# A change to a kernel

A Trainium2 kernel in Tile for eight cores. Each change is traced through the code before it is run; then its result is given, and at the end why.

## The inputs

From the reference program:

~~~python
D_MODEL = 1024
BATCH = 1
SEQ = 256
DEPTH = 1
HGRN_HEADS = 8
HGRN_DK = D_MODEL // HGRN_HEADS
HGRN_DV = D_MODEL // HGRN_HEADS
HGRN_CHUNK = 64
MOBA_HEADS = 8
MOBA_HD = D_MODEL // MOBA_HEADS
MOBA_BLOCK = 256
MOBA_TOPK = 3
MOBA_QCHUNK = 16
ROPE_THETA = 10000.0
D_FF = ((8 * D_MODEL + 3 * 256 - 1) // (3 * 256)) * 256
N_PROJ = 2 * HGRN_HEADS * HGRN_DK + 2 * HGRN_HEADS * HGRN_DV + 3 * MOBA_HEADS * MOBA_HD + 2 * D_MODEL
DN_ALPHA = (2.0 * DEPTH) ** 0.25
DN_BETA = (8.0 * DEPTH) ** -0.25
LN_EPS = 1e-5
RMS_EPS = 1e-6
kernel_name = 'hybrid_hgrn2_moba_deepnorm'
_drawn_inputs = setup_float32
def setup_float32(seed: int = 0) -> dict:
    key = jax.random.key(0)
    ks = jax.random.split(key, 16)
    def nrm(k, shape, scale):
        return jax.random.normal(k, shape, jnp.float32) * scale
    d_a = HGRN_HEADS * HGRN_DV
    d_b = MOBA_HEADS * MOBA_HD
    return {
        'x': nrm(ks[0], (BATCH, SEQ, D_MODEL), 1.0),
        'w_in': nrm(ks[1], (DEPTH, D_MODEL, N_PROJ), D_MODEL ** -0.5),
        'lb_logits': nrm(ks[2], (DEPTH + 1, HGRN_HEADS * HGRN_DK), 0.1),
        'hgrn_norm_w': 1.0 + nrm(ks[3], (DEPTH, d_a), 0.02),
        'w_branch_a': nrm(ks[4], (DEPTH, d_a, D_MODEL), d_a ** -0.5),
        'w_branch_b': nrm(ks[5], (DEPTH, d_b, D_MODEL), d_b ** -0.5),
        'b_gate': nrm(ks[6], (DEPTH, 2 * D_MODEL), 0.1),
        'w_out': nrm(ks[7], (DEPTH, D_MODEL, D_MODEL), D_MODEL ** -0.5 * DN_BETA),
        'ln1_w': 1.0 + nrm(ks[8], (DEPTH, D_MODEL), 0.02),
        'ln1_b': nrm(ks[9], (DEPTH, D_MODEL), 0.02),
        'w_ffn_in': nrm(ks[10], (DEPTH, D_MODEL, 2 * D_FF), D_MODEL ** -0.5),
        'w_ffn_down': nrm(ks[11], (DEPTH, D_FF, D_MODEL), D_FF ** -0.5 * DN_BETA),
        'ln2_w': 1.0 + nrm(ks[12], (DEPTH, D_MODEL), 0.02),
        'ln2_b': nrm(ks[13], (DEPTH, D_MODEL), 0.02),
    }
def setup_float32(seed=0):
    import zlib
    import numpy as np
    out = dict(_drawn_inputs(seed))
    spreads = {}
    factors = {'lb_logits': 8.0,
     'hgrn_norm_w': 24.97,
     'b_gate': 7.994,
     'ln1_w': 2.88,
     'ln1_b': 2.726,
     'ln2_w': 24.012,
     'ln2_b': 22.881,
     'w_branch_b': 3.19}
    for name, (base, spread) in spreads.items():
        noise = np.random.default_rng([zlib.crc32(name.encode()), seed]).standard_normal(out[name].shape)
        drawn = base * np.exp(spread * noise) if base else spread * noise
        out[name] = jnp.asarray(drawn.astype(out[name].dtype))
    for name, factor in factors.items():
        out[name] = (out[name] * factor).astype(out[name].dtype)
    return out
def setup_inputs():
    return {k: jnp.asarray(v).astype(jnp.bfloat16) for k, v in setup_float32(0).items()}
~~~

## The kernel

This version passes the check below.

~~~python
import numpy as np
import ml_dtypes
import concourse.bass as bass
import concourse.tile as tile
from concourse import mybir
from concourse.replica_groups import get_hbm_peer
BF = mybir.dt.bfloat16
F32 = mybir.dt.float32
A = mybir.AluOpType
AF = mybir.ActivationFunctionType
AX8 = ("core_a", "core_b", "hbm")
GROUP = [list(range(8))]
D = 1024
S = 256
NK = 8
FF = 2816
FC = FF // 8
ALPHA = 2.0 ** 0.25
LN_EPS = 1e-5
RMS_EPS = 1e-6
SCALE = 128 ** -0.5
LB_MIN = 5e-5
def input_shard_spec():
    return {
        "lb_logits": (None, AX8),
        "hgrn_norm_w": (None, AX8),
        "w_branch_a": (None, None, AX8),
        "w_branch_b": (None, None, AX8),
        "w_out": (None, None, AX8),
        "w_ffn_down": (None, AX8, None),
    }
def _rope_tables():
    half = 64
    inv = 10000.0 ** (-np.arange(half, dtype=np.float64) / half)
    ang = np.arange(S, dtype=np.float64)[None, :] * inv[:, None]
    c, s = np.cos(ang), np.sin(ang)
    t = np.concatenate([np.concatenate([c, c], 0), np.concatenate([-s, s], 0)], 1) * 128 ** -0.25
    return t.astype(ml_dtypes.bfloat16)
def _block_ones():
    i = np.arange(128) // 8
    return (i[:, None] == i[None, :]).astype(np.float32) / 1024
def kernel(tc: tile.TileContext, ins: dict, outs: list) -> None:
    nc = tc.nc
    V, SC, P, T, SY = nc.vector, nc.scalar, nc.gpsimd, nc.tensor, nc.sync
    out = outs[0]
    rope_d = nc.inline_tensor(_rope_tables(), name="rope_tab")
    bo_d = nc.inline_tensor(_block_ones(), name="blk_ones")
    with tc.sbuf_pool(name="sb", bufs=1) as sb, tc.psum_pool(name="ps", bufs=7) as pp, \
            tc.psum_pool(name="wp", bufs=1) as wpool:
        def tl(shape, dt, name):
            return sb.tile(shape, dt, name=name)
        def ps(name, dt=F32):
            n = 512 if dt == F32 else 1024
            return pp.tile([128, n], dt, name=name, tag="ps")
        xn = tl([128, 2, D], BF, "xn")
        xsrc = ins["x"][0].rearrange("(a p) d -> p a d", p=128)
        vrow = tl([32, 128], BF, "vrow")
        lrow = tl([2, 128], BF, "lrow")
        wz = tl([128, 512], BF, "wz")
        V.memset(vrow[:], 0.0)
        V.memset(wz[:], 0.0)
        SY.dma_start(out=lrow[:], in_=ins["lb_logits"][:, :])
        for a in range(2):
            SC.dma_start(out=xn[:, a, :], in_=xsrc[:, a, :])
        pid = SY.partition_id()
        pid_p = P.partition_id()
        wr = ins["w_in"][0].rearrange("(k p) n -> p k n", p=128)
        G_HQ, G_HF, G_HI, G_HG, G_MQ, G_MK, G_MV, G_GA, G_GB = range(9)
        wt = {}
        pair, odd = (pid >> 1).with_bounds(max_val=3), pid & 1
        def load_group(g):
            t = tl([128, NK, 128], BF, f"w{g}")
            SY.dma_start(out=t[:], in_=wr[:, :, bass.ds(pid * 128 + g * 1024, 128)])
            wt[g] = t
        def load_pair(g0, g1):
            t = tl([128, NK, 256], BF, f"w{g0}")
            SY.dma_start(out=t[:], in_=wr[:, :, bass.ds(pair * 256 + odd * ((g1 - g0) * 1024) + g0 * 1024, 256)])
            wt[g0] = t
        load_group(G_HF)
        load_group(G_HQ)
        rope = tl([128, 2, S], BF, "rope")
        load_pair(G_MQ, G_MK)
        load_pair(G_HI, G_MV)
        SY.dma_start(out=rope[:], in_=rope_d[:, :].rearrange("p (c t) -> p c t", c=2))
        load_group(G_HG)
        SY.dma_start(out=vrow[0:8, :], in_=ins["ln1_w"][0].rearrange("(r c) -> r c", c=128))
        SY.dma_start(out=vrow[8:16, :], in_=ins["ln1_b"][0].rearrange("(r c) -> r c", c=128))
        SY.dma_start(out=vrow[16:17, :], in_=ins["hgrn_norm_w"][:, :])
        SY.dma_start(out=vrow[17:19, :],
                     in_=ins["b_gate"][0, bass.ds(pair * 256 + odd * 1024, 256)].rearrange("(a n) -> a n", a=2))
        SY.dma_start(out=vrow[21:22, :], in_=ins["ln1_w"][:, bass.ds(pid * 128, 128)])
        SY.dma_start(out=vrow[22:23, :], in_=ins["ln1_b"][:, bass.ds(pid * 128, 128)])
        load_pair(G_GA, G_GB)
        wb = {}
        def load_w(nm, gate):
            t = tl([128, NK, 128], BF, nm + "_t")
            if gate:
                gate(t[0:1, 0, 0:1])
            SY.dma_start(out=t[:], in_=ins[nm][0].rearrange("(p k) n -> p k n", k=NK))
            wb[nm] = t
        def v_gate(ap):
            V.memset(ap, 0.0)
        def load_branch():
            load_w("w_branch_a", v_gate)
            load_w("w_branch_b", v_gate)
        def load_out():
            load_w("w_out", lambda ap: SC.activation(ap, wz[0:1, 0:1], AF.Copy))
        wfi = tl([128, NK, 2, FC], BF, "wfi")
        wfd = tl([128, 3, D], BF, "wfd")
        bo = tl([128, 128], F32, "bo")
        lnv = tl([128, 4, 128], BF, "lnv")
        wfsrc = ins["w_ffn_in"][0].rearrange("(k p) n -> p k n", p=128)
        def load_wfi(k, n, eng=V):
            if eng is V:
                V.memset(wfi[0:1, k:k + n, 0, 0:1], 0.0)
            else:
                SC.activation(wfi[0:1, k:k + n, 0, 0:1], wz[0:1, 0:n].unsqueeze(2), AF.Copy)
            for i in range(k, k + n):
                SY.dma_start(out=wfi[:, i], in_=wfsrc[:, i, :].rearrange("p (j f) -> p j f", j=2)
                             [:, :, bass.ds(pid * FC, FC)])
        def load_wfd():
            V.memset(wfd[0:1, 0, 0:1], 0.0)
            SY.dma_start(out=wfd[:, 0:2, :], in_=ins["w_ffn_down"][0, 0:256].rearrange("(k p) n -> p k n", p=128))
            V.memset(wfd[0:1, 2, 0:1], 0.0)
            SY.dma_start(out=wfd[0:96, 2, :], in_=ins["w_ffn_down"][0, 256:352])
        def load_tail():
            V.memset(bo[0:1, 0:1], 0.0)
            SY.dma_start(out=bo[:], in_=bo_d[:, :])
            for i, nm in enumerate(("ln1_w", "ln1_b", "ln2_w", "ln2_b")):
                v = ins[nm][0].rearrange("(j c) -> j c", c=128)
                V.memset(lnv[0:1, i, 0:1], 0.0)
                SY.dma_start(out=lnv[:, i, :], in_=v.unsqueeze(0).broadcast_to([16, 8, 128]))
        ident = tl([128, 128], BF, "ident")
        P.memset(ident[:], 1.0)
        P.affine_select(out=ident[:], in_=ident[:], compare_op=A.is_equal, fill=0.0, base=0,
                        pattern=[[-1, 128]], channel_multiplier=1)
        mneg = tl([128, 128], BF, "mneg")
        P.memset(mneg[:], 0.0)
        P.affine_select(out=mneg[:], in_=mneg[:], compare_op=A.is_ge, fill=-30000.0, base=0,
                        pattern=[[-1, 128]], channel_multiplier=1)
        m01 = tl([128, 128], BF, "m01")
        P.memset(m01[:], 1.0)
        P.affine_select(out=m01[:], in_=m01[:], compare_op=A.is_ge, fill=0.0, base=0,
                        pattern=[[1, 128]], channel_multiplier=-1)
        zrow = wz[0:1, 0:128]
        cst = tl([128, 8], F32, "cst")
        P.memset(cst[:, 0:1], 0.0)
        P.memset(cst[:, 1:2], LN_EPS)
        P.memset(cst[:, 2:3], -0.5)
        P.memset(cst[:, 3:4], RMS_EPS)
        P.memset(cst[:, 4:5], 40.0)
        eps3 = tl([128, 3], F32, "eps3")
        P.memset(eps3[:], 0.0)
        P.memset(eps3[:, 1:2], LN_EPS * 128)
        H = range(2)
        yaA = [tl([128, NK, 128], BF, f"yaA{h}") for h in H]
        ybA = [tl([128, NK, 128], BF, f"ybA{h}") for h in H]
        gA = [tl([128, NK, 128], BF, f"gA{h}") for h in H]
        rA = [tl([128, NK, 128], BF, f"rA{h}") for h in H]
        stA = [tl([128, NK, 3], F32, f"stA{h}") for h in H]
        rO = [tl([128, 128], BF, f"rO{h}") for h in H]
        pA = [tl([128, NK, 128], BF, f"pA{h}") for h in H]
        oA = [tl([128, D], BF, f"oA{h}") for h in H]
        QK, HV, GG = [tl([128, 2, S], BF, n) for n in ("QK", "HV", "GG")]
        shared = [t[:] for l in ((QK, HV, GG), yaA, ybA, gA, rA, stA, rO, pA, oA) for t in l]
        with tc.collective(replica_groups=GROUP, shared_outs=shared, sems=21) as cc:
            sems = list(cc.sems)
            def bcast(i, dst, src, **kw):
                inc = cc.remote_dma_broadcast_einops(dst, src, remote_sem=sems[i], local_sem=sems[20], **kw)
                cc.wait_inc(sems[20], nc.gpsimd.remote_dma_broadcast_local_sem_inc, acquire_for_writing=[src])
                cc.wait_inc(sems[i], inc, acquire=[dst])
            ET = mybir.EngineType
            def swap(i, dst, src):
                for arm in tc.SwitchCoreId([ET.Pool], n=128):
                    e = arm.logical % 2
                    peer = get_hbm_peer(arm.pa)
                    to = ((0x00ff, 1 - e, peer.peer_routing_id, peer.peer_pid),
                          (0xff00, e, arm.pa.rid, arm.pa.pnc))
                    cc.remote_dma_fused(
                        [bass.RemoteDMATransfer(
                            dma_engine_mask=m, srcs=[bass.Src(src[:, a, :])],
                            dsts=[bass.Dst(dst[:, e, :], rid=rid, pnc=pnc, write_sem=sems[i].sem)])
                            for m, a, rid, pnc in to], local_sem=sems[20])
                    cc.wait_inc(sems[20], 16, acquire_for_writing=[src[:]])
                cc.wait_inc(sems[i], 16, acquire=[dst[:]])
            man = tc.manual_schedule(engines={ET.PE, ET.Activation, ET.DVE, ET.Pool})
            man.__enter__()
            SC.preload_act_table_set("natural_log_exp_and_others")
            wps = wpool.tile([128, 512], F32, name="wps")
            def warm(n):
                for _ in range(n):
                    T.matmul(wps[:, 0:512], wz[:, 0:128], wz[:], start=True, stop=True)
            warm(6)
            xT = tl([128, NK, S], BF, "xT")
            for a in range(2):
                for q in range(2):
                    pt = ps(f"xt{a}{q}", BF)
                    for i in range(4):
                        k = 4 * q + i
                        T.transpose(pt[:, 128 * i:128 * (i + 1)], xn[:, a, 128 * k:128 * (k + 1)], ident[:])
                    dst = xT[:, 4 * q:4 * q + 4, 128 * a:128 * (a + 1)]
                    src = pt[:, 0:512].rearrange("p (k t) -> p k t", k=4)
                    if q == 0:
                        V.tensor_copy(dst, src)
                    else:
                        SC.activation(dst, src, AF.Copy)
            def projT(g, name, a=0):
                p = ps(name)
                for k in range(NK):
                    T.matmul(p[:, 0:S], wt[g][:, k, 128 * a:128 * (a + 1)], xT[:, k, :],
                             start=(k == 0), stop=(k == NK - 1))
                return p
            def projN(g, name, n=128):
                p = ps(name)
                for h in H:
                    for k in range(NK):
                        T.matmul(p[:, n * h:n * (h + 1)], xT[:, k, 128 * h:128 * (h + 1)], wt[g][:, k, :],
                                 start=(k == 0), stop=(k == NK - 1))
                return p
            pl = ps("pl", BF)
            T.transpose(pl[:, 0:2], lrow[:], ident[0:2, 0:2])
            lcol = tl([128, 2], F32, "lcol")
            V.tensor_copy(lcol[:], pl[:, 0:2])
            lt = tl([128, 8], F32, "lt")
            LD, LE, LP, LB, LBF, L1M = [slice(i, i + 1) for i in range(6)]
            V.tensor_tensor(lt[:, LD], lcol[:, 1:2], lcol[:, 0:1], A.subtract)
            V.tensor_scalar(lt[:, LD], lt[:, LD], 40.0, -40.0, A.min, A.max)
            SC.activation(lt[:, LE], lt[:, LD], AF.Exp)
            SC.activation(lt[:, LP], lt[:, LE], AF.Ln, bias=1.0)
            SC.activation(lt[:, LB], lt[:, LP], AF.Exp, scale=-1.0)
            p_hf = projT(G_HF, "p_hf")
            zc = tl([128, S], F32, "zc")
            V.tensor_scalar(zc[:], p_hf[:, 0:S], -40.0, None, A.max)
            V.tensor_scalar(lt[:, LBF], lt[:, LB], LB_MIN, None, A.max)
            V.tensor_tensor(lt[:, L1M], lt[:, LD], lt[:, LP], A.subtract)
            Ez = tl([128, S], F32, "Ez")
            SC.activation(Ez[:], zc[:], AF.Exp, scale=-1.0)
            l2 = tl([128, S], F32, "l2")
            SC.activation(l2[:], Ez[:], AF.Ln, scale=lt[:, LBF], bias=1.0)
            l1 = tl([128, S], F32, "l1")
            SC.activation(l1[:], Ez[:], AF.Ln, bias=1.0)
            warm(2)
            p_hq = projT(G_HQ, "p_hq")
            warm(2)
            qc = tl([128, S], F32, "qc")
            V.tensor_scalar(qc[:], p_hq[:, 0:S], -40.0, None, A.max)
            Eq = tl([128, S], F32, "Eq")
            SC.activation(Eq[:], qc[:], AF.Exp, scale=-1.0)
            G = tl([128, S], F32, "G")
            V.tensor_tensor_scan(G[:], l2[:], l1[:], 0.0, A.add, A.subtract)
            w1 = tl([128, S], F32, "w1")
            P.tensor_tensor(w1[:], zc[:], l1[:], A.add)
            lq = tl([128, S], F32, "lq")
            SC.activation(lq[:], Eq[:], AF.Ln, bias=1.0)
            Gv = G[:].rearrange("p (b s) -> p b s", s=16)
            aC = tl([128, S], F32, "aC")
            aCv = aC[:].rearrange("p (b s) -> p b s", s=16)
            V.tensor_tensor(aCv, Gv, Gv[:, :, 7:8].broadcast_to([128, 16, 16]), A.subtract)
            Mc = Gv[:, :, 7]
            ca = tl([128, 56], F32, "ca")
            M2 = Mc.rearrange("p (m u) -> p m u", u=2)
            M4 = Mc.rearrange("p (m u) -> p m u", u=4)
            M8 = Mc.rearrange("p (m u) -> p m u", u=8)
            c4 = lambda o: ca[:, o:o + 8].rearrange("p (m u) -> p m u", u=2)
            c8 = lambda o: ca[:, o:o + 8].rearrange("p (m u) -> p m u", u=4)
            kg = tl([128, S], F32, "kg")
            V.tensor_tensor(kg[:], w1[:], aC[:], A.add)
            aq = tl([128, S], F32, "aq")
            V.tensor_tensor(aq[:], aC[:], lq[:], A.subtract)
            P.tensor_tensor(ca[:, 0:8], M2[:, :, 1], M2[:, :, 0], A.subtract)
            P.tensor_tensor(c8(32), M8[:, :, 4:8], M8[:, :, 3:4].broadcast_to([128, 2, 4]), A.subtract)
            P.tensor_tensor(ca[:, 40:48], Mc[:, 7:8].broadcast_to([128, 8]), Mc[:, 0:8], A.subtract)
            P.tensor_tensor(ca[:, 48:56], Mc[:, 8:16], Mc[:, 7:8].broadcast_to([128, 8]), A.subtract)
            V.tensor_tensor(c4(8), M4[:, :, 1:2].broadcast_to([128, 4, 2]), M4[:, :, 0:2], A.subtract)
            V.tensor_tensor(c4(16), M4[:, :, 2:4], M4[:, :, 1:2].broadcast_to([128, 4, 2]), A.subtract)
            V.tensor_tensor(c8(24), M8[:, :, 3:4].broadcast_to([128, 2, 4]), M8[:, :, 0:4], A.subtract)
            qkr = tl([128, 2, S], BF, "qkr")
            p_qk = [projT(G_MQ, f"p_qk{a}", a) for a in range(2)]
            sw = tl([128, 2, S], BF, "sw")
            t0, t1 = [tl([128, 2, S], BF, f"qk_{i}") for i in range(2)]
            def rope_swap(a):
                p = p_qk[a][:, 0:S]
                SC.activation(sw[64:128, a, :], p[0:64, :], AF.Copy)
                SC.activation(sw[0:64, a, :], p[64:128, :], AF.Copy)
            def rope_t0(a):
                V.tensor_tensor(t0[:, a, :], p_qk[a][:, 0:S], rope[:, 0, :], A.mult)
            def rope_t1(a):
                V.tensor_tensor(t1[:, a, :], sw[:, a, :], rope[:, 1, :], A.mult)
            def rope_add(a):
                V.tensor_tensor(qkr[:, a, :], t0[:, a, :], t1[:, a, :], A.add)
            rope_swap(0)
            KC = tl([128, S], BF, "KC")
            SC.activation(KC[:], kg[:], AF.Exp, scale=-1.0, bias=lt[:, L1M])
            cf = tl([128, 56], F32, "cf")
            SC.activation(cf[:], ca[:], AF.Exp)
            eq = tl([128, S], F32, "eq")
            SC.activation(eq[:], aq[:], AF.Exp)
            rope_t0(0)
            rope_t0(1)
            rope_swap(1)
            rope_t1(0)
            QC = tl([128, S], BF, "QC")
            V.tensor_tensor(QC[:], p_hq[:, 0:S], eq[:], A.mult)
            rope_add(0)
            rope_t1(1)
            KB = tl([128, 8, 2, 16], BF, "KB")
            KC2 = KC[:].rearrange("p (m u s) -> p m u s", u=2, s=16)
            V.tensor_copy(KB[:, :, 1, :], KC2[:, :, 1, :])
            rope_add(1)
            load_branch()
            def lvl(src, b, first, off, name, eng=V):
                n = 128 // b
                u = b // 16
                t = tl([128, n, u, 16], BF, name)
                sv = src[:].rearrange("p (m w u s) -> p m w u s", w=2, u=u, s=16)
                eng.tensor_tensor(t[:], sv[:, :, 0 if first else 1],
                                  cf[:, off:off + n * u].rearrange("p (m u) -> p m u", u=u)
                                  .unsqueeze(3).broadcast_to([128, n, u, 16]), A.mult)
                return t[:].rearrange("p m u s -> p (m u s)")
            K64 = lvl(KC, 64, True, 24, "K64", P)
            K32 = lvl(KC, 32, True, 8, "K32", P)
            K128 = lvl(KC, 128, True, 40, "K128", P)
            Q64 = lvl(QC, 64, False, 32, "Q64", P)
            swap(17, QK, qkr)
            qr, kr = QK[:, 0, :], QK[:, 1, :]
            V.tensor_tensor(KB[:, :, 0, :], KC2[:, :, 0, :],
                            cf[:, 0:8].unsqueeze(2).broadcast_to([128, 8, 16]), A.mult)
            Q32 = lvl(QC, 32, False, 16, "Q32")
            Q128 = lvl(QC, 128, False, 48, "Q128", P)
            KBf = KB[:].rearrange("p m u s -> p m (u s)")
            hvl = tl([128, 2, S], BF, "hvl")
            p_hv = projN(G_HI, "p_hv", 256)
            for h in H:
                SC.activation(hvl[:, :, 128 * h:128 * (h + 1)],
                              p_hv[:, S * h:S * (h + 1)].rearrange("p (a c) -> p a c", a=2), AF.Copy)
            swap(18, HV, hvl)
            load_out()
            load_wfi(0, 3, SC)
            hv, mv = [HV[:, j, :].rearrange("p (h c) -> p h c", h=2) for j in range(2)]
            def hgrn_scores(h):
                a_ps = ps(f"a{h}")
                T.matmul(a_ps[:, 0:128], zrow, zrow, start=True, stop=False)
                for b in range(4):
                    m = 4 * h + b
                    t0 = 128 * h + 32 * b
                    T.matmul(a_ps[32 * b:32 * b + 16, 32 * b:32 * b + 16], KC[:, t0:t0 + 16], QC[:, t0:t0 + 16],
                             start=False, stop=False)
                    T.matmul(a_ps[32 * b:32 * b + 32, 32 * b + 16:32 * b + 32], KBf[:, m, :],
                             QC[:, t0 + 16:t0 + 32], start=False, stop=False)
                for b in range(2):
                    o = 32 * (2 * h + b)
                    T.matmul(a_ps[64 * b:64 * b + 32, 64 * b + 32:64 * b + 64], K32[:, o:o + 32], Q32[:, o:o + 32],
                             start=False, stop=False)
                T.matmul(a_ps[0:64, 64:128], K64[:, 64 * h:64 * h + 64], Q64[:, 64 * h:64 * h + 64],
                         start=False, stop=False)
                T.matmul(a_ps[:, 0:128], zrow, zrow, start=False, stop=True)
                return a_ps
            def hgrn_mask(h, a_ps):
                aT = tl([128, 128], BF, f"aT{h}")
                V.tensor_tensor(aT[:], a_ps[:, 0:128], m01[:], A.mult)
                return aT
            def hgrn_mm(h, aT, aT2):
                o_ps = ps(f"o{h}")
                if h:
                    T.matmul(o_ps[:, 0:128], aT2[:], hv[:, 0, :], start=True, stop=False)
                T.matmul(o_ps[:, 0:128], aT[:], hv[:, h, :], start=(h == 0), stop=True)
                return o_ps
            def hgrn_sq(h, o_ps):
                st = tl([128, 4], F32, f"rst{h}")
                sq = tl([128, 128], BF, f"rsq{h}")
                SC.activation(sq[:], o_ps[:, 0:128], AF.Square, scale=128 ** -0.5, accum_out=st[:, 0:1])
                return st
            def hgrn_y(h, o_ps, st):
                y = tl([128, 128], BF, f"ya{h}")
                V.scalar_tensor_tensor(y[:], o_ps[:, 0:128], st[:, 1:2], hgs[:, 128 * h:128 * (h + 1)],
                                       A.mult, A.mult)
                return y
            def hgrn_send(h, y):
                yt = ps(f"yt{h}", BF)
                T.transpose(yt[:, 0:128], y[:], ident[:])
                yT = tl([128, 128], BF, f"yaT{h}")
                V.tensor_scalar(yT[:], yt[:, 0:128], vcol[:, 16:17], None, A.mult)
                bcast(2 * h + 1, yaA[h][:], yT[:], repeat="R (a k) t -> S (R a) k t", sizes=dict(k=8))
            def att_scores(h):
                n = 128 * (h + 1)
                s_ps = ps(f"s{h}")
                T.matmul(s_ps[:, 0:n], qr[:, 128 * h:128 * (h + 1)], kr[:, 0:n], start=True, stop=False)
                T.matmul(s_ps[:, n - 128:n], ident[:], mneg[:], start=False, stop=True)
                return s_ps
            def att_max(h, s_ps):
                sm = tl([128, 4], F32, f"sm{h}")
                V.reduce_max(sm[:, 0:1], s_ps[:, 0:128 * (h + 1)], axis=mybir.AxisListType.X, negate=True)
                return sm
            def att_exp(h, s_ps, sm):
                n = 128 * (h + 1)
                pr = tl([128, n], BF, f"pr{h}")
                SC.activation(pr[:], s_ps[:, 0:n], AF.Exp, bias=sm[:, 0:1], accum_out=sm[:, 2:3])
                return pr, sm
            def att_norm(h, pr, sm):
                n = 128 * (h + 1)
                pn = tl([128, n], BF, f"pn{h}")
                V.tensor_scalar(pn[:], pr[:], sm[:, 3:4], None, A.mult)
                return pn
            def att_tr(h, pn):
                n = 128 * (h + 1)
                pt = ps(f"pt{h}", BF)
                for j in range(h + 1):
                    T.transpose(pt[:, 128 * j:128 * (j + 1)], pn[:, 128 * j:128 * (j + 1)], ident[:])
                pT = tl([128, n], BF, f"pT{h}")
                V.tensor_copy(pT[:], pt[:, 0:n])
                return pT
            y_ps = [None, None]
            def att_mm(h, pT):
                y_ps[h] = ps(f"yb{h}")
                for j in range(h + 1):
                    T.matmul(y_ps[h][:, 0:128], mv[:, j, :], pT[:, 128 * j:128 * (j + 1)],
                             start=(j == 0), stop=(j == h))
            def att_send(h):
                yT = tl([128, 128], BF, f"ybT{h}")
                V.tensor_copy(yT[:], y_ps[h][:, 0:128])
                bcast(2 * h, ybA[h][:], yT[:], repeat="R (a k) t -> S (R a) k t", sizes=dict(k=8))
            p_hg = projN(G_HG, "p_hg")
            hgt = [tl([128, S], F32, f"hg{i}") for i in range(5)]
            SC.activation(hgt[0][:], p_hg[:, 0:S], AF.Relu, bias=cst[:, 4:5])
            s0 = att_scores(0)
            s1 = att_scores(1)
            pv = ps("pv", BF)
            T.transpose(pv[:, 0:32], vrow[:], ident[0:32, 0:32])
            sm0 = att_max(0, s0)
            SC.activation(hgt[1][:], hgt[0][:], AF.Exp, scale=-1.0, bias=cst[:, 4:5])
            a0 = hgrn_scores(0)
            e0 = att_exp(0, s0, sm0)
            sm1 = att_max(1, s1)
            a1 = hgrn_scores(1)
            SC.activation(hgt[2][:], hgt[1][:], AF.Ln, bias=1.0)
            aT0 = hgrn_mask(0, a0)
            a2 = ps("a2")
            T.matmul(a2[:, 0:128], K128, Q128, start=True, stop=True)
            e1 = att_exp(1, s1, sm1)
            o0 = hgrn_mm(0, aT0, None)
            hgs = hgt[4]
            p_g = [ps(f"p_g{a}") for a in range(2)]
            def gate_mm(a, k0, k1):
                for k in range(k0, k1):
                    T.matmul(p_g[a][:, 0:S], wt[G_GA][:, k, 128 * a:128 * (a + 1)], xT[:, k, :],
                             start=(k == 0), stop=(k == NK - 1))
            gate_mm(0, 0, 4)
            vcol = tl([128, 32], F32, "vcol")
            V.tensor_copy(vcol[:], pv[:, 0:32])
            vh = tl([128, 8], F32, "vh")
            P.tensor_scalar(vh[:, 0:6], vcol[:, 16:22], 0.5, None, A.mult)
            V.reciprocal(e0[1][:, 3:4], e0[1][:, 2:3])
            aT1 = hgrn_mask(1, a1)
            pn0 = att_norm(0, *e0)
            aT2 = tl([128, 128], BF, "aT2")
            V.tensor_copy(aT2[:], a2[:, 0:128])
            rsq0 = hgrn_sq(0, o0)
            SC.activation(hgt[3][:], hgt[2][:], AF.Exp, scale=-1.0)
            SC.activation(rsq0[:, 2:3], rsq0[:, 0:1], AF.Ln, bias=cst[:, 3:4])
            pT0 = att_tr(0, pn0)
            o1 = hgrn_mm(1, aT1, aT2)
            gate_mm(0, 4, 8)
            rsq1 = hgrn_sq(1, o1)
            SC.activation(rsq0[:, 1:2], rsq0[:, 2:3], AF.Exp, scale=-0.5)
            SC.preload_act_table_set("silu_and_others")
            V.reciprocal(e1[1][:, 3:4], e1[1][:, 2:3])
            pn1 = att_norm(1, *e1)
            V.tensor_tensor(hgs[:], p_hg[:, 0:S], hgt[3][:], A.mult)
            xoa = tl([128, 2, 128], F32, "xoa")
            P.tensor_scalar(xoa[:], xn[:, :, bass.ds(pid_p * 128, 128)], ALPHA, None, A.mult)
            att_mm(0, pT0)
            att_send(0)
            P.tensor_scalar(rsq1[:, 2:3], rsq1[:, 0:1], RMS_EPS, None, A.add)
            P.tensor_tensor(rsq1[:, 1:2], rsq1[:, 2:3], cst[:, 2:3], A.pow)
            gate_mm(1, 0, 4)
            y0 = hgrn_y(0, o0, rsq0)
            pT1 = att_tr(1, pn1)
            gate_mm(1, 4, 5)
            hgrn_send(0, y0)
            gate_mm(1, 5, 8)
            att_mm(1, pT1)
            y1 = hgrn_y(1, o1, rsq1)
            ggl = tl([128, 2, S], BF, "ggl")
            for a in range(2):
                SC.activation(ggl[:, a, :], p_g[a][:, 0:S], AF.Tanh, scale=0.5, bias=vh[:, 1 + a:2 + a])
            SC.preload_act_table_set("natural_log_exp_and_others")
            swap(19, GG, ggl)
            att_send(1)
            hgrn_send(1, y1)
            def merge(h):
                ts = slice(128 * h, 128 * (h + 1))
                m = []
                for j, w, y in ((1, wb["w_branch_b"], ybA[h]), (0, wb["w_branch_a"], yaA[h])):
                    z = ps(f"z{j}{h}")
                    for k in range(NK):
                        T.matmul(z[:, 0:128], w[:, k, :], y[:, k, :], start=(k == 0), stop=(k == NK - 1))
                    t = tl([128, 128], BF, f"m{j}{h}")
                    V.scalar_tensor_tensor(t[:], GG[:, j, ts], 1.0, z[:, 0:128], A.add, A.mult)
                    m.append(t)
                g = tl([128, 128], BF, f"g{h}")
                V.tensor_tensor(g[:], m[0][:], m[1][:], A.add)
                bcast(4 + h, gA[h][:], g[:], repeat="R (a k) t -> S (R a) k t", sizes=dict(k=8))
            wo = wb["w_out"]
            rN = [tl([128, 128], BF, f"rN{h}") for h in H]
            def mix(h):
                rn = ps(f"rn{h}")
                for k in range(NK):
                    T.matmul(rn[:, 0:128], gA[h][:, k, :], wo[:, k, :], start=(k == 0), stop=(k == NK - 1))
                st = tl([128, 3], F32, f"pst{h}")
                V.scalar_tensor_tensor(rN[h][:], rn[:, 0:128], 0.5, xoa[:, h, :], A.mult, A.add,
                                       accum_out=st[:, 0:1])
                return st
            def mix_sq(h, st):
                sq = tl([128, 128], BF, f"rnsq{h}")
                V.scalar_tensor_tensor(sq[:], rN[h][:], 1.0, rN[h][:], A.mult, A.mult, accum_out=st[:, 1:2])
                V.tensor_scalar(st[:, 2:3], st[:, 0:1], -1.0 / D, None, A.mult)
                bcast(8 + h, stA[h][:], st[:], repeat="R p f -> S p R f")
            def ln1_red(h):
                o = tl([128, 8], F32, f"ln1{h}")
                V.tensor_reduce(o[:, 0:3], stA[h][:].rearrange("p r f -> p f r"), axis=mybir.AxisListType.X, op=A.add)
                return o
            def ln1_stats(h, o):
                V.scalar_tensor_tensor(o[:, 3:4], o[:, 0:1], o[:, 2:3], o[:, 1:2], A.mult, A.add)
                SC.activation(o[:, 4:5], o[:, 3:4], AF.Ln, scale=1.0 / D, bias=cst[:, 1:2])
                SC.activation(o[:, 5:6], o[:, 4:5], AF.Exp, scale=-0.5)
                return o[:, 2:3], o[:, 5:6]
            def center(eng, dst, src, o):
                eng.tensor_scalar(dst, src, *o, A.add, A.mult)
            xh = [tl([128, 128], BF, f"xh{h}") for h in H]
            def send_own(h):
                bcast(10 + h, rO[h][:], xh[h][:], rearrange="R (S p) c -> S (p R) c")
            def ffn_mm(h, x, k0, k1, hp=None):
                hp = hp or [ps(f"h{j}{h}") for j in range(2)]
                for k in range(k0, k1):
                    for j in range(2):
                        T.matmul(hp[j][:, 0:FC], x[:, k, :], wfi[:, k, j, :], start=(k == 0), stop=(k == NK - 1))
                return hp
            def ffn_act(h, hp):
                s = tl([128, FC], BF, f"fs{h}")
                SC.activation(s[:], hp[0][:, 0:FC], AF.Silu)
                act = tl([128, FC], BF, f"act{h}")
                V.tensor_tensor(act[:], hp[1][:, 0:FC], s[:], A.mult)
                return act
            def ffn_tr(h, act, dve=False):
                at = ps(f"at{h}", BF)
                T.transpose(at[:, 0:128], act[:, 0:128], ident[:])
                T.transpose(at[:, 128:256], act[:, 128:256], ident[:])
                T.transpose(at[0:96, 256:384], act[:, 256:352], ident[:])
                aT = tl([128, 3, 128], BF, f"actT{h}")
                V.tensor_copy(aT[:, 0:2, :], at[:, 0:256].rearrange("p (f t) -> p f t", f=2))
                if dve:
                    V.tensor_copy(aT[0:96, 2, :], at[0:96, 256:384])
                else:
                    SC.activation(aT[0:96, 2, :], at[0:96, 256:384], AF.Copy)
                return aT
            def ffn_down(h, aT, n, f0=0, f1=3, dp=None):
                dp = dp or ps(f"dp{n}{h}")
                for f in range(f0, f1):
                    kk = 128 if f < 2 else 96
                    T.matmul(dp[:, 0:512], aT[0:kk, f, :], wfd[0:kk, f, :].rearrange("p (j n c) -> p n j c", n=2, c=128)[:, n],
                             start=(f == 0), stop=(f == 2))
                return dp
            parts = [tl([128, 2, 512], BF, f"part{h}") for h in H]
            def part_copy(h, n, dp):
                part = parts[h]
                if h == 0:
                    dst = part[:].rearrange("p a b -> p (a b)").rearrange("p (j n c) -> p n j c", n=2, c=128)[:, n]
                    src = dp[:, 0:512].rearrange("p (j c) -> p j c", c=128)
                if h == 0:
                    SC.activation(dst, src, AF.Copy)
                if h == 0 and n:
                    bcast(12, pA[0][:], part[:].rearrange("p a b -> p (a b)"), rearrange="R (S p) (j c) -> S (p j) R c",
                          sizes=dict(j=8))
            def own(h):
                t = tl([128, 128], F32, f"x1n{h}")
                V.tensor_tensor(t[:], rO[h][:], lnv[:, 0, :], A.mult)
                V.tensor_tensor(t[:], t[:], lnv[:, 1, :], A.add)
                return t
            def final_sum(h, x1):
                yp = ps(f"yp{h}")
                for r in range(NK):
                    T.matmul(yp[:, 0:128], ident[:], pA[h][:, r, :], start=(r == 0), stop=(r == NK - 1))
                z = tl([128, 128], F32, f"z2{h}")
                st = tl([128, 3], F32, f"fst{h}")
                V.scalar_tensor_tensor(z[:], x1[:], ALPHA, yp[:, 0:128], A.mult, A.add, accum_out=st[:, 0:1])
                V.tensor_scalar(st[:, 2:3], st[:, 0:1], -1.0, None, A.mult)
                sq = tl([128, 128], BF, f"fsq{h}")
                V.scalar_tensor_tensor(sq[:], z[:], 1.0, z[:], A.mult, A.mult, accum_out=st[:, 1:2])
                return z, st
            fob = [tl([128, 128], BF, f"fob{h}") for h in H]
            def final_ln(h, z, st):
                bp = ps(f"bp2{h}")
                T.matmul(bp[:, 0:3], bo[:], eps3[:], start=True, stop=False)
                T.matmul(bp[:, 0:3], bo[:], st[:], start=False, stop=True)
                o = tl([128, 8], F32, f"fln{h}")
                V.tensor_scalar(o[:, 1:2], bp[:, 0:1], bp[:, 2:3], bp[:, 1:2], A.mult, A.add)
                SC.activation(o[:, 3:4], o[:, 1:2], AF.Ln)
                SC.activation(o[:, 2:3], o[:, 3:4], AF.Exp, scale=-0.5)
                t = tl([128, 128], F32, f"fo{h}")
                V.scalar_tensor_tensor(t[:], z[:], bp[:, 0:1], lnv[:, 2, :], A.subtract, A.mult)
                return t, o
            def final_out(h, t, o):
                ob = fob[h]
                V.scalar_tensor_tensor(ob[:], t[:], o[:, 2:3], lnv[:, 3, :], A.mult, A.add)
                bcast(14 + h, oA[h][:], ob[:], repeat="R (p j) c -> S (R p) (j c)", sizes=dict(j=8))
                SY.dma_start(out=out[0, 128 * h:128 * (h + 1), :], in_=oA[h][:])
            merge(0)
            load_wfi(3, 2)
            merge(1)
            mix_sq(0, mix(0))
            bcast(6, rA[0][:], rN[0][:], repeat="R p c -> S p R c")
            load_wfi(5, 2)
            warm(4)
            so0 = ln1_stats(0, ln1_red(0))
            st1 = mix(1)
            warm(4)
            x0 = tl([128, NK, 128], BF, "x0")
            x1T0 = tl([128, NK, 128], BF, "x1T0")
            xt0 = {}
            def x1n(k, eng=V):
                center(eng, x0[:, k:k + 2, :], rA[0][:, k:k + 2, :], so0)
            def x1tr(k):
                for i in range(k, k + 2):
                    xt0[i] = ps(f"x0t{i}", BF)
                    T.transpose(xt0[i][:, 0:128], x0[:, i, :], ident[:])
            def x1t(k):
                src = xt0[k][:, 0:128]
                if k % 2:
                    SC.activation(x1T0[:, k, :], src, AF.Identity, scale=vcol[:, k:k + 1], bias=vcol[:, 8 + k:9 + k])
                else:
                    V.tensor_scalar(x1T0[:, k, :], src, vcol[:, k:k + 1], vcol[:, 8 + k:9 + k], A.mult, A.add)
            x1n(0)
            mix_sq(1, st1)
            load_wfi(7, 1)
            load_wfd()
            x1n(6, P)
            x1n(2)
            x1tr(0)
            x1tr(2)
            x1t(1)
            x1t(0)
            o1 = ln1_red(1)
            x1n(4)
            x1t(3)
            so1 = ln1_stats(1, o1)
            x1t(2)
            hp0 = ffn_mm(0, x1T0, 0, 1)
            x1tr(4)
            ffn_mm(0, x1T0, 1, 2, hp0)
            x1t(5)
            x1t(4)
            center(V, xh[1][:], rN[1][:], so1)
            x1tr(6)
            x1t(7)
            x1t(6)
            SC.preload_act_table_set("silu_and_others")
            center(P, xh[0][:], rN[0][:], so0)
            ffn_mm(0, x1T0, 2, 4, hp0)
            xt1 = ps("x1t", BF)
            T.transpose(xt1[:, 0:128], xh[1][:], ident[:])
            rT = tl([128, 128], BF, "rT")
            V.tensor_scalar(rT[:], xt1[:, 0:128], vcol[:, 21:22], vcol[:, 22:23], A.mult, A.add)
            bcast(7, rA[1][:], rT[:], repeat="R p t -> S p R t")
            send_own(0)
            send_own(1)
            load_tail()
            ffn_mm(0, x1T0, 4, 8, hp0)
            hp1 = ffn_mm(1, rA[1], 0, 4)
            act0 = ffn_act(0, hp0)
            aT0 = ffn_tr(0, act0)
            ffn_mm(1, rA[1], 4, 8, hp1)
            s1 = tl([128, FC], BF, "fs1")
            act1 = tl([128, FC], BF, "act1")
            at1 = ps("at1", BF)
            aT1 = tl([128, 3, 128], BF, "actT1")
            CS = (slice(0, 256), slice(256, FC))
            for c in CS:
                SC.activation(s1[:, c], hp1[0][:, c], AF.Silu)
            dn0 = ffn_down(0, aT0, 0)
            for c in CS:
                V.tensor_tensor(act1[:, c], hp1[1][:, c], s1[:, c], A.mult)
            part_copy(0, 0, dn0)
            dn0b = ffn_down(0, aT0, 1, 0, 1)
            for f in range(2):
                T.transpose(at1[:, 128 * f:128 * (f + 1)], act1[:, 128 * f:128 * (f + 1)], ident[:])
            V.tensor_copy(aT1[:, 0:2, :], at1[:, 0:256].rearrange("p (f t) -> p f t", f=2))
            at1b = ps("at1b", BF)
            T.transpose(at1b[0:96, 0:128], act1[:, 256:352], ident[:])
            V.tensor_copy(aT1[0:96, 2, :], at1b[0:96, 0:128])
            ffn_down(0, aT0, 1, 1, 3, dn0b)
            part_copy(0, 1, dn0b)
            for n in range(2):
                for u in range(2):
                    dp = ps(f"dp{n}{u}1")
                    for f in range(3):
                        kk = 128 if f < 2 else 96
                        T.matmul(dp[:, 0:256], aT1[0:kk, f, :],
                                 wfd[0:kk, f, :].rearrange("p (j n c) -> p n j c", n=2, c=128)[:, n, 2 * u:2 * u + 2],
                                 start=(f == 0), stop=(f == 2))
                    dst = parts[1][:, n, 256 * u:256 * (u + 1)]
                    if u == 0:
                        V.tensor_copy(dst, dp[:, 0:256])
                    else:
                        SC.activation(dst, dp[:, 0:256], AF.Copy)
                bcast(13 + 3 * n, pA[1][n::2], parts[1][:, n, :], rearrange="R (S p) (j c) -> S (p j) R c",
                      sizes=dict(j=4))
            SC.preload_act_table_set("natural_log_exp_and_others")
            x1_0 = own(0)
            x1_1 = own(1)
            z0 = final_sum(0, x1_0)
            z1 = final_sum(1, x1_1)
            f0 = final_ln(0, *z0)
            f1 = final_ln(1, *z1)
            final_out(0, *f0)
            final_out(1, *f1)
            P.memset(fob[1][0:1, 0:1], 0.0)
            man.__exit__(None, None, None)
~~~

## The check

Each version is built for the chip and then run in the instruction-level simulator with its race detector on. The run must end, and the outputs must be finite and agree with the reference within bounds. A version can fail by a data race, a semaphore race, a deadlock, NaN or inf, wrong values, a read of memory that it has not written, or a refusal by the build. The simulator fills memory that was never written with NaN and refuses most reads of bytes that still belong to an earlier tile. Tile gives a tile its slot at its first write; tiles of one tag take their slots in the order in which the code first writes them, while other ready work may be reordered; a deadlock over slots is found when the kernel is built.

## Change 1, to the kernel above

~~~diff
--- before.py
+++ after.py
@@ -3,6 +3,7 @@
 import concourse.bass as bass
 import concourse.tile as tile
 from concourse import mybir
+from concourse.libnrt import PhysicalAddress, get_dma_mask_from_physical, logical_to_physical_core_id
 from concourse.replica_groups import get_hbm_peer
 BF = mybir.dt.bfloat16
 F32 = mybir.dt.float32
@@ -160,9 +161,9 @@
         stA = [tl([128, NK, 3], F32, f"stA{h}") for h in H]
         rO = [tl([128, 128], BF, f"rO{h}") for h in H]
         pA = [tl([128, NK, 128], BF, f"pA{h}") for h in H]
-        oA = [tl([128, D], BF, f"oA{h}") for h in H]
+        yd = [nc.dram_tensor(f"yd{h}", [128, D], BF) for h in H]
         QK, HV, GG = [tl([128, 2, S], BF, n) for n in ("QK", "HV", "GG")]
-        shared = [t[:] for l in ((QK, HV, GG), yaA, ybA, gA, rA, stA, rO, pA, oA) for t in l]
+        shared = [t[:] for l in ((QK, HV, GG), yaA, ybA, gA, rA, stA, rO, pA) for t in l] + [y[:, :] for y in yd]
         with tc.collective(replica_groups=GROUP, shared_outs=shared, sems=21) as cc:
             sems = list(cc.sems)
             def bcast(i, dst, src, **kw):
@@ -183,6 +184,22 @@
                             for m, a, rid, pnc in to], local_sem=sems[20])
                     cc.wait_inc(sems[20], 16, acquire_for_writing=[src[:]])
                 cc.wait_inc(sems[i], 16, acquire=[dst[:]])
+            def gather(i, dst, src):
+                for arm in tc.SwitchCoreId([ET.Pool], n=128):
+                    r = arm.logical % 8
+                    root = logical_to_physical_core_id(arm.logical - r)
+                    pa = PhysicalAddress.from_phys(root)
+                    mask = get_dma_mask_from_physical(arm.pa.phys, root)
+                    cc.remote_dma_fused(
+                        [bass.RemoteDMATransfer(
+                            dma_engine_mask=mask, srcs=[bass.Src(src[:])],
+                            dsts=[bass.Dst(dst[16 * r:16 * (r + 1), :].rearrange("p (j c) -> (p j) c", j=8),
+                                           rid=pa.rid, pnc=pa.pnc, write_sem=sems[i].sem)])], local_sem=sems[20])
+                    cc.wait_inc(sems[20], bin(mask).count("1"), acquire_for_writing=[src[:]])
+                    if r == 0:
+                        n = sum(bin(get_dma_mask_from_physical(logical_to_physical_core_id(arm.logical + q), root))
+                                .count("1") for q in range(8))
+                        cc.wait_inc(sems[i], n, acquire=[dst[:, :]])
             man = tc.manual_schedule(engines={ET.PE, ET.Activation, ET.DVE, ET.Pool})
             man.__enter__()
             SC.preload_act_table_set("natural_log_exp_and_others")
@@ -602,8 +619,8 @@
             def final_out(h, t, o):
                 ob = fob[h]
                 V.scalar_tensor_tensor(ob[:], t[:], o[:, 2:3], lnv[:, 3, :], A.mult, A.add)
-                bcast(14 + h, oA[h][:], ob[:], repeat="R (p j) c -> S (R p) (j c)", sizes=dict(j=8))
-                SY.dma_start(out=out[0, 128 * h:128 * (h + 1), :], in_=oA[h][:])
+                gather(14 + h, yd[h], ob)
+                SY.dma_start(out=out[0, 128 * h:128 * (h + 1), :], in_=yd[h][:, :])
             merge(0)
             load_wfi(3, 2)
             merge(1)
~~~

### Trace

1. The diff by hunk.
   - Hunk 1 imports `PhysicalAddress`, `get_dma_mask_from_physical` and `logical_to_physical_core_id`.
   - Hunk 2 drops the SBUF tiles `oA0`, `oA1` ([128, 1024] BF) and adds DRAM tensors `yd0`, `yd1` of the same shape. The `shared` list is changed to match.
   - Hunk 3 adds `gather(i, dst, src)`: a switch over 128 core ids on Pool, one transfer per arm, waits on `sems[20]`, and in some arms a wait on `sems[i]`.
   - Hunk 4 replaces the `bcast` in `final_out` with `gather(14 + h, yd[h], ob)`. The output DMA now reads `yd[h]`.

2. Do old users of `oA` remain? `oA` occurred in its allocation, in the `shared` list and in the two lines of `final_out`. All four places are changed. SBUF shrinks by 2 × 2048 = 4096 bytes per partition, so space is not in question.

3. Are the placed bytes right? The old pattern was `"R (p j) c -> S (R p) (j c)"` with j=8: source partition 8p+j of core R goes to row 16R+p, columns 128j to 128j+127.
   - The new destination is `dst[16 * r:16 * (r + 1), :].rearrange("p (j c) -> (p j) c", j=8)`, so row 8p+j of a [128, 128] view matches source partition 8p+j.
   - r=0 fills rows 0 to 15, r=3 fills 48 to 63, r=7 fills 112 to 127.
   - A source row is 256 contiguous bytes, and so is a destination row. The eight slices are disjoint and cover 128 rows, and the mapping equals the old one.

4. Is a DRAM destination legal for a remote transfer? The Trainium skill's page "Debugging Trainium Hangs" speaks of a remote DMA into HBM as a kind of remote write, so the hardware has such a path. The source is SBUF and nothing touches PSUM. The last use of a crossbar transpose does not arise, because no `transpose=True` DMA exists in the kernel. How `shared_outs` registers a DRAM view is not printed.

5. Do the semaphore counts agree?
   - In `swap`, two transfers of eight engines each raise `sems[20]` by 16, and the receiver gets 8 from its peer and 8 from itself, waiting for 16. So one increment per engine in the mask is the rule.
   - In `gather`, one transfer raises the local semaphore by popcount(mask), and the wait uses `bin(mask).count("1")`.
   - At the root, eight senders q=0..7 contribute the popcount of the mask from core q to the root. The `n` formula sums exactly those eight, with the same function and arguments. For r=0, q=0 is the root's own transfer, which is also included.

6. Does an arm-dependent increment upset `sems[20]`? Arms differ in the count they wait for, whereas `swap` uses 16 in every arm. Each core executes only its own arm, and both the increment and the wait in it use that arm's mask. A counter summed over traced arms at build time would already have made `swap` wait for 128 × 16. The passing `swap` runs with 128 arms, so the accounting is per executed path.

7. Are `sems[14]` and `sems[15]` shared with another transfer? The index uses are 0 to 3, 4 and 5, 6 and 7, 8 and 9, 10 and 11, 12, 13 and 16 (from `13 + 3 * n`), 17 to 19, and 20 for local completion. Only `gather` has 14 and 15, one h each. Different increments cannot meet one wait.

8. Could Pool deadlock? The root's Pool blocks in `gather(14)` until all eight cores have sent h=0. A sender needs `ob` on DVE, which rests on `pA[0]`, `rO` and `lnv`. The root's share of those was broadcast before its `gather`. `final_out(1)` follows on Pool on every core, and its `ob` is produced on DVE without Pool. No cycle appears. The last `P.memset(fob[1][0:1, 0:1], 0.0)` follows the local wait, which acquires `src` for writing.

9. Who writes `yd[h]` before `SY.dma_start(... in_=yd[h][:, :])` on the root? The eight remote writes do. The Trainium skill's DMA page says the full count means all data landed. The wait for `n` carries `acquire=[dst[:, :]]`, so on the root the read follows complete data.

10. Who writes `yd[h]` on a core with r=1, 4 or 7? The destination of every transfer is `rid=pa.rid, pnc=pa.pnc` with `pa = PhysicalAddress.from_phys(root)`, and root is `logical_to_physical_core_id(arm.logical - r)`. For logical 1, r=1 and the root is logical 0; for logical 7 it is also logical 0. No transfer names cores 1 to 7, and no memset or local DMA writes `yd` there.

11. Is the output DMA limited to the root? `SY.dma_start(out=out[0, 128 * h:128 * (h + 1), :], in_=yd[h][:, :])` stands outside the switch, so all eight cores execute it. On seven of them it copies 128 × 1024 elements of DRAM that nothing wrote, for h=0 and again for h=1. Never-written memory holds NaN, so the `out` of these cores is NaN in all 256 rows. Before the change the broadcast delivered to every core.

12. Can an unprinted fact save it? If the check takes only core 0's `out`, the root's copy is complete and right by steps 3, 5 and 9. The printed check says the outputs must be finite and names no single core. `input_shard_spec` covers inputs only.

13. Weighing: addressing, counts, ordering and progress close. The surviving fault holds on every schedule: seven of eight cores copy unwritten `yd` to their output, so NaN is expected there. The doubt is whether those outputs are looked at. The forecast is NaN in an output, with a considerable chance of a pass if only the root is compared.

Verdict before the run: it produces NaN or inf (chance of passing: 46 in 100).

### Result

The version produced NaN or inf.

~~~text
concourse.bass_interp.WorkerFailure: Worker process crashed during simulation: 2 (exit code 1), 3 (exit code 1), 4 (exit code 1), 5 (exit code 1), 6 (exit code 1), 7 (exit code 1), 8 (exit code 1)
Worker 2 raised bass_rust.NonfiniteError: yd0 has 131072 nan elements, 100%
(The other workers' errors are in this exception's `raised`, and on stderr.)
~~~

## Trying a fix

Steps 10 and 11 found this fault. The 131072 nan elements of `yd0` are its 128 × 1024 elements, 100% unwritten. Worker 2 raised the error; workers 3 to 8 also crashed, worker 1 did not. Only the root may read `yd`, so the copy belongs in its arm.

~~~diff
--- before.py
+++ after.py
@@ -201,4 +201,5 @@
                                 .count("1") for q in range(8))
                         cc.wait_inc(sems[i], n, acquire=[dst[:, :]])
+                        P.dma_start(out=out[0, 128 * (i - 14):128 * (i - 13), :], in_=dst[:, :])
             man = tc.manual_schedule(engines={ET.PE, ET.Activation, ET.DVE, ET.Pool})
             man.__enter__()
@@ -621,5 +622,4 @@
                 V.scalar_tensor_tensor(ob[:], t[:], o[:, 2:3], lnv[:, 3, :], A.mult, A.add)
                 gather(14 + h, yd[h], ob)
-                SY.dma_start(out=out[0, 128 * h:128 * (h + 1), :], in_=yd[h][:, :])
             merge(0)
             load_wfi(3, 2)
~~~

The copy now stands in the arms with `r == 0`, behind the acquired count `n`, so no other core reads its unwritten `yd0` or `yd1`. Indices 14 and 15 give rows 0 to 127 and 128 to 255. Each core's `ob` needs nothing from the root's copy, so Pool should progress. The main risk is that `out` on the seven other cores stays unwritten and might be examined; a DMA inside a Pool arm is the smaller risk. Chance of passing: 58 in 100.

The patched version passed the check.

The run confirms that, with the copy in the `r == 0` arms, the check passes even though seven cores leave `out` unwritten. The patch cures the fault; no chip run was made. It keeps the gather but gives up an overlap: the copy moves from `SY` to Pool's queue, so the root's Pool must wait for all h=0 data before its h=1 send. Both `yd` copies are covered.

## Why change 1 failed

The rule is the check's: memory that was never written holds NaN, and an acquired count orders a read but supplies no data on a core that no transfer names. A reader after the join waits for the largest count over the arms, which the join pads in elsewhere. In the earlier kernel the same DMA read `oA[h]`, which `bcast` filled on all eight cores.

On a chip the seven cores would copy stale DRAM into outputs that the passing version never writes, while the root's output is complete, so only the checker objects.

The trace in hindsight. The forecast was right; steps 10 and 11 decided it. Step 8 is false: "The root's Pool blocks in `gather(14)`": here `cc.wait_inc` itself executes nothing and holds no engine; later users of its buffers wait. Step 8 also counts `lnv` among what "was broadcast"; each core loads it with its own DMAs in `load_tail`. Step 6's "the accounting is per executed path" fails after the join, where the largest count over the arms is awaited. Step 13's "considerable chance of a pass if only the root is compared" is false: the error names the DMA's source, so the seven reads fail whichever `out` is compared. Steps 12 and 13 guessed at that selection; the patched version leaves seven outputs unwritten and passes, so likely only the root's counts. The run does not show step 11's NaN in "all 256 rows" of `out`; the error names `yd0` alone.

To carry over. When an all-core broadcast becomes a gather to one root, check that every core that reads the destination has had it written, by a transfer or by itself. A read after the join runs on all cores, also on those that received nothing; moving it into the root's arm is one way to keep them out.
